# A change to a kernel

A Trainium2 kernel in raw Bass. Each change is traced through the code before it is run; then its result is given, and at the end why.

## The inputs

From the reference program:

~~~python
D_MODEL = 1024
BATCH = 1
SEQ = 2048
DEPTH = 1
GRID_W = 64
HEAD_DIM = 64
N_Q_HEADS = 8
N_KV_HEADS = 2
Q_PER_KV = N_Q_HEADS // N_KV_HEADS
ATTN_WIDTH = N_Q_HEADS * HEAD_DIM
KV_WIDTH = N_KV_HEADS * HEAD_DIM
N_FOURIER_GROUPS = 4
FOURIER_GROUP_DIM = 128
FOURIER_WIDTH = N_FOURIER_GROUPS * FOURIER_GROUP_DIM
IN_WIDTH = ATTN_WIDTH + 2 * KV_WIDTH + FOURIER_WIDTH + 2 * D_MODEL
ROPE_THETA = 10000.0
ROPE_PAIRS_PER_AXIS = HEAD_DIM // 4
Q_BLOCK = 128
D_FF = 2816
CONV_WIDTH = 3
NORM_EPS = 1e-6
kernel_name = "hybrid_gqa_fnet_convffn_block"
_drawn_inputs = setup_inputs
def setup_inputs(seed: int = 0) -> dict:
    key = jax.random.key(seed)
    ks = jax.random.split(key, 19)
    L = DEPTH
    def nrm(k, shape, scale):
        return jax.random.normal(k, shape, jnp.float32) * scale
    return {
        "x": nrm(ks[0], (BATCH, SEQ, D_MODEL), 1.0),
        "c": nrm(ks[1], (BATCH, D_MODEL), 1.0),
        "w_ada": nrm(ks[2], (L, D_MODEL, 6 * D_MODEL), 0.5 * D_MODEL ** -0.5),
        "b_ada": nrm(ks[3], (L, 6 * D_MODEL), 0.01),
        "mix_pre_g": 1.0 + nrm(ks[4], (L, D_MODEL), 0.02),
        "w_in": nrm(ks[5], (L, D_MODEL, IN_WIDTH), D_MODEL ** -0.5),
        "q_norm_g": 1.0 + nrm(ks[6], (L, HEAD_DIM), 0.02),
        "k_norm_g": 1.0 + nrm(ks[7], (L, HEAD_DIM), 0.02),
        "b_gate": nrm(ks[8], (L, 2 * D_MODEL), 0.01),
        "w_attn_branch": nrm(ks[9], (L, ATTN_WIDTH, D_MODEL), ATTN_WIDTH ** -0.5),
        "w_fourier_branch": nrm(ks[10], (L, FOURIER_WIDTH, D_MODEL), FOURIER_WIDTH ** -0.5),
        "w_out": nrm(ks[11], (L, D_MODEL, D_MODEL), D_MODEL ** -0.5),
        "mix_post_g": 1.0 + nrm(ks[12], (L, D_MODEL), 0.02),
        "ffn_pre_g": 1.0 + nrm(ks[13], (L, D_MODEL), 0.02),
        "w_up": nrm(ks[14], (L, D_MODEL, 2 * D_FF), D_MODEL ** -0.5),
        "conv_w": nrm(ks[15], (L, CONV_WIDTH, 2 * D_FF), CONV_WIDTH ** -0.5),
        "conv_b": nrm(ks[16], (L, 2 * D_FF), 0.01),
        "w_down": nrm(ks[17], (L, D_FF, D_MODEL), D_FF ** -0.5),
        "ffn_post_g": 1.0 + nrm(ks[18], (L, D_MODEL), 0.02),
    }
def setup_inputs(seed=0):
    import zlib
    import numpy as np
    out = dict(_drawn_inputs(seed))
    spreads = {}
    factors = {'b_ada': 3.787,
     'mix_pre_g': 8.0,
     'q_norm_g': 8.0,
     'k_norm_g': 8.0,
     'b_gate': 38.752,
     'mix_post_g': 8.0,
     'ffn_pre_g': 19.392,
     'conv_b': 40.302,
     'ffn_post_g': 33.136}
    for name, (base, spread) in spreads.items():
        noise = np.random.default_rng([zlib.crc32(name.encode()), seed]).standard_normal(out[name].shape)
        drawn = base * np.exp(spread * noise) if base else spread * noise
        out[name] = __import__('jax').numpy.asarray(drawn.astype(out[name].dtype))
    for name, factor in factors.items():
        out[name] = (out[name] * factor).astype(out[name].dtype)
    return out
~~~

## The kernel

This version passes the check below. Parts that the changes do not touch are left out, as marked.

~~~python
import math
from contextlib import ExitStack
import numpy as np
import concourse.bass as bass
from concourse import mybir
F32 = mybir.dt.float32
F32R = mybir.dt.float32r
ALU = mybir.AluOpType
ACT = mybir.ActivationFunctionType
AX = mybir.AxisListType
P = 128
D = 1024
S = 2048
# ... lines 14 to 16 left out
NB = S // BLK
HD = 64
NH = 8
NQC = NH * HD // P
NKV = 2
NG = 4
# ... lines 23 to 29 left out
K1 = N1 // 2 + 1
# ... lines 31 to 41 left out
    def sem(self, name):
        handle = self.ctx.enter_context(self.nc.semaphore(f"{self.tag}_{name}"))
        self.sem_nums.append(handle.num)
        return handle
# ... lines 46 to 58 left out
            def _(sp):
                sp.dma_start(ident[:], ident_d).then_inc(loaded, 16)
                sp.wait_ge(loaded, 16)
            @block.vector
            def _(dve):
                dve.memset(ones[:], 1.0)
        return loaded.num
class Ada:
    KINDS = ("shift", "scale", "gate")
    def __init__(self, r, slots, parts, c_act, w_ada, b_cols, b_ada, pre_g, post_g, ones, mod, gate_rows):
# ... lines 69 to 74 left out
        self.gains = r.sb("ada_gains", [P, 2, KD])
# ... lines 76 to 84 left out
    def load_small(self, sp):
        sp.dma_start(self.bias[:], self.b_cols).then_inc(self.s_small, 16)
        sp.dma_start(self.gains[:], self.pre_g).then_inc(self.s_small, 16)
    def load(self, sp, i, first=0, last=KD):
# ... lines 89 to 94 left out
    def load_row(self, sp, i):
        part = self.parts[i]
        before = self.gates.index(part)
        if before:
            sp.wait_ge(self.s_out, 16 * before)
        sp.dma_start(self.brow[:], self.b_ada[:, part * D:(part + 1) * D].broadcast_to([P, D])).then_inc(self.s_row, 16)
        j = part // 3
# ... lines 102 to 117 left out
    def over_partitions(self, pe, i):
        pe.wait_ge(self.s_acc, KD * (i + 1))
        acc = self.acc[:, i % 2, :]
        if self.parts[i] % 3 == 2:
            if self.gates.index(self.parts[i]):
# ... lines 123 to 131 left out
    def finish(self, dve, i):
        part = self.parts[i]
        j, kind = part // 3, self.KINDS[part % 3]
        dve.wait_ge(self.s_sum, i + 1)
        if kind == "gate":
            dve.wait_ge(self.s_row, 32 * (self.gates.index(part) + 1))
# ... lines 138 to 142 left out
        dst = self.mod[:, 2 * j + 1, :] if kind == "shift" else self.col[:]
        dve.tensor_tensor(dst, self.ps_col[:, KD * i:KD * (i + 1)], self.bias[:, part * KD:(part + 1) * KD], ALU.add)\
            .then_inc(self.s_fin, 1)
        if kind == "scale":
            dve.wait_ge(self.s_fin, 2 * i + 1)
            dve.scalar_tensor_tensor(self.mod[:, 2 * j, :], self.col[:], 1.0, self.gains[:, j, :], ALU.add, ALU.mult)\
# ... lines 149 to 151 left out
def norm_phase(nc, tag, x_d, nblocks, ident, scale, shift, hT_hi, hT_lo, make_ada=None, c_d=None, c_act=None,
# ... lines 153 to 156 left out
    with Res(nc, tag) as r:
# ... lines 158 to 165 left out
        if make_ada:
            s_c, s_silu = r.sem("c_loaded"), r.sem("silu")
# ... lines 168 to 174 left out
        def low_part(engine, n, done):
            b, k = divmod(n, KD)
            cols = slice(b * BLK, (b + 1) * BLK)
            engine.wait_ge(s_hi, n + 1)
            engine.tensor_tensor(hT_lo[:, k, cols], full[:, n % RING, :], hT_hi[:, k, cols], ALU.subtract).then_inc(done, 1)
        with r.block() as block:
            @block.sync
            def _(sp):
                def load_x(b):
                    if b >= 2:
                        sp.wait_ge(s_tr, (b - 1) * KD)
                    for j in range(TB):
                        sp.dma_start(x[b % 2][:, j, :], x_d[b * TB + j]).then_inc(s_x[b % 2][j], 16)
                if make_ada:
                    sp.dma_start(c_raw[:], c_d).then_inc(s_c, 16)
                    ada.load(sp, 0, 0, 4)
                    load_x(0)
                    ada.load(sp, 0, 4)
                    ada.load_small(sp)
                    ada.load(sp, 1)
                else:
                    load_x(0)
                if wu:
                    for j in range(2):
                        wu.load(sp, 0, j)
                for b in range(1, nblocks):
                    load_x(b)
            @block.scalar
            def _(act):
# ... lines 204 to 212 left out
                if make_ada:
                    act.wait_ge(s_c, 16)
# ... lines 215 to 264 left out
            def _(pool):
                for n in range(nblocks * KD):
                    if n % KD not in ON_DVE:
                        low_part(pool, n, s_lo_pool)
            @block.tensor
            def _(pe):
                if make_ada:
                    ada.over_partitions(pe, 0)
                for b in range(nblocks):
                    pe.wait_ge(s_xn, (b + 1) * TB)
                    for k in range(KD):
                        n = b * KD + k
                        if make_ada and n == RING:
                            ada.over_partitions(pe, 1)
                        if n >= RING:
                            pe.wait_ge(s_full, n - RING + 1)
                        for j in range(TB):
                            m = pe.transpose(ps[:, n % RING, j * P:(j + 1) * P], x[b % 2][:, j, k * P:(k + 1) * P], ident[:])
                        m.then_inc(s_tr, 1)
def f_phase(nc, w_f, hT_hi, hT_lo, f_d, make_ada):
    with Res(nc, "fin") as r:
# ... lines 286 to 296 left out
        with r.block() as block:
            @block.sync
            def _(sp):
                for k in range(KD):
                    if k >= WS:
                        sp.wait_ge(s_lo, k - WS + 1)
                    sp.dma_start(w_st[:, k % WS, :], w_f[k]).then_inc(s_w[k % WS], 16)
                ada.load_small(sp)
                for i in range(4):
                    ada.load(sp, i)
                    if ada.parts[i] in ada.gates:
                        ada.load_row(sp, i)
                        ada.store_row(sp, i)
                sp.wait_ge(ada.s_out, 32)
                for i in range(4):
                    sp.wait_ge(s_out[i], 16 * NT // 4)
            @block.vector
            def _(dve):
                for k in range(KD):
                    dve.wait_ge(s_w[k % WS], 16 * (k // WS + 1))
                    dve.tensor_copy(w_hi[:, k, :], w_st[:, k % WS, :]).then_inc(s_hi, 1)
                    dve.wait_ge(s_hi, k + 1)
                    dve.tensor_tensor(w_lo[:, k, :], w_st[:, k % WS, :], w_hi[:, k, :], ALU.subtract).then_inc(s_lo, 1)
                for i in range(4):
                    ada.accumulate(dve, i)
                    ada.finish(dve, i)
            @block.scalar
            def _(act):
                for t in range(NT):
                    act.wait_ge(s_mm, t + 1)
                    if t >= 4:
                        act.wait_ge(s_out[t % 4], 16 * (t // 4))
                    act.activation(out[:, t % 4, :], ps[:, t % 4, :], ACT.Copy).then_inc(s_ev, 1)
                    act.wait_ge(s_ev, t + 1)
                    act.dma_start(f_d[t], out[:, t % 4, :]).then_inc(s_out[t % 4], 16)
            @block.tensor
            def _(pe):
                for t in range(NT):
                    if t in ADA_AT:
                        ada.over_partitions(pe, ADA_AT.index(t))
                    if t >= 4:
                        pe.wait_ge(s_ev, t - 3)
                    for k in range(KD):
                        if t == 0:
                            pe.wait_ge(s_lo, k + 1)
                        cols = slice(t * P, (t + 1) * P)
                        m = product3(pe, ps[:, t % 4, :], hT_hi[:, k, cols], hT_lo[:, k, cols],
                                     w_hi[:, k, :], w_lo[:, k, :], k == 0, k == KD - 1)
                    m.then_inc(s_mm, 1)
def proj_phase(nc, w_z, hT_hi, hT_lo, b_gate, qk_g, rope_cos, rope_sin, swap_d, head_mean_d, ident, f_d, qkv_d, gates_d,
               z_d, kv_d):
    NQKV = NQC + 2
    C1, C2, C3 = (math.cos(2 * math.pi * n / N1) for n in (1, 2, 3))
# ... lines 350 to 353 left out
    with Res(nc, "proj") as r:
# ... lines 355 to 359 left out
        cos, sin = side[:, 0, :], side[:, 1, :]
        bg = r.sb("bg", [P, 2 * KD])
        gains = r.sb("gains", [P, NQC + 1])
        v_st = r.sb("v_st", [P, BLK])
        swap, head_mean = v_st[:, 0:P], v_st[:, P:2 * P]
# ... lines 365 to 368 left out
        z, eo, z_hi, z_lo = (side[:, a, :].rearrange("p (n c) -> p n c", n=N1) for a in range(4))
        z_hi, z_lo = z_hi.bitcast(F32R), z_lo.bitcast(F32R)
        k_st = r.sb("k_st", [P, NKV, BLK])
        kv = r.sb("kv", [P, NKV, 2, BLK], F32R)
# ... lines 373 to 375 left out
        s_c, s_eps, s_bcol = r.sem("consts"), r.sem("eps_written"), r.sem("bias_at_hand")
        s_w = [r.sem(f"w_loaded{i}") for i in range(2)]
        s_hi, s_lo, s_mm, s_zg, s_ms, s_std, s_rot, s_out, s_rope = (
            r.sem(n) for n in ("w_hi_made", "w_lo_made", "products", "zg_sq", "mean_swap", "root", "rotated", "v_or_gate", "rope"))
        s_f, s_dft, s_z, s_zst = (r.sem(n) for n in ("f_loaded", "dft_steps", "z_split", "z_stored"))
        s_k, s_v, s_tr, s_kv, s_kvst = (r.sem(n) for n in ("k_loaded", "v_loaded", "v_turned", "kv_steps", "kv_stored"))
        s_st = [r.pool_dma_sem(f"stored{n}") for n in range(NB)]
# ... lines 383 to 395 stand in the diff
                        sp.wait_ge(s_lo, 2 * i + u + 1)
                        load(2 * i + u + 2, u)
                def load_f(g):
                    src = f_d.rearrange("t p c -> p t c")[:, :, bass.ds(g * P, P)]
                    sp.dma_start(z, src).then_inc(s_f, 16)
                def load_kv(g):
                    cols = bass.ds(g * BLK, BLK)
                    sp.dma_start(v_st[:], qkv_d[NQC + 1][:, cols]).then_inc(s_v, 16)
                    for a in range(NKV):
                        for half in range(2):
                            sp.dma_start(k_st[half * HD:(half + 1) * HD, a, :],
                                         qkv_d[NQC, a * HD:(a + 1) * HD][:, cols]).then_inc(s_k, 16)
                def store_kv(g):
                    sp.wait_ge(s_kv, KVS * (g + 1))
                    for a in range(NKV):
                        sp.dma_start(kv_d[a][:, :, bass.ds(g * BLK, BLK)], kv[:, a].bitcast(F32)).then_inc(s_kvst, 16)
# ... lines 412 to 416 left out
                def body(g, first, last):
                    for j in range(PER):
# ... lines 419 to 424 left out
                        if j == 2:
                            sp.wait_ge(s_z, 2 * (g + 1))
                            for part, src in enumerate((z_hi, z_lo)):
                                at = z_d[part, bass.ds(g, 1)].rearrange("o p c -> (o p) c")
                                sp.dma_start(at, side[:, 2 + part, :]).then_inc(s_zst, 16)
# ... lines 430 to 437 left out
                sp.wait_ge(s_kvst, 16 * NKV * NG)
            @block.gpsimd
            def _(pool):
                with pool.Fori(0, NQC + 1) as c:
                    for n in range(NB):
                        pool.wait_ge(s_rot, 4 * c + n + 1)
                        pool.dma_start(qkv_d[bass.ds(c, 1), :, n * BLK:(n + 1) * BLK], out[:, n, :]).then_inc(s_st[n], 16)
                for n in range(NB):
                    pool.wait_ge(s_out, n + 1)
                    pool.dma_start(qkv_d[NQC + 1, :, n * BLK:(n + 1) * BLK], out[:, n, :]).then_inc(s_st[n], 16)
                with pool.Fori(0, 2 * KD) as g:
                    for n in range(NB):
                        pool.wait_ge(s_out, 4 * g + 4 + n + 1)
                        pool.dma_start(gates_d[n, bass.ds(g, 1), :, :], out[:, n, :]).then_inc(s_st[n], 16)
                for n in range(NB):
                    pool.wait_ge(s_st[n], 16 * NC)
            @block.scalar
            def _(act):
# ... lines 456 to 464 left out
                act.wait_ge(s_c, 16 * 6)
                act.wait_ge(s_eps, 1)
                for c in range(NQC + 1):
# ... lines 468 to 470 left out
                    for n in range(NB):
# ... lines 472 to 474 left out
                        act.activation(zg[:, n % 2, :], ps[:, n, :], ACT.Copy, scale=gains[:, c:c + 1])
# ... lines 476 to 489 left out
                with act.Fori(0, KD - 1) as i:
                    for u in range(2):
                        next_hi(2 * i + NQKV + u, i + NQKV // 2, u)
                        act.activation(bcol[:, u:u + 1], bg[:, bass.ds(2 * i + u, 1)], ACT.Copy).then_inc(s_bcol, 1)
# ... lines 494 to 496 left out
                chunk_out(NC - 2, ACT.Sigmoid, bias=bg[:, 2 * KD - 2:2 * KD - 1])
                chunk_out(NC - 1, ACT.Sigmoid, bias=bg[:, 2 * KD - 1:2 * KD])
            @block.vector
            def _(dve):
# ... lines 501 to 505 left out
                dve.wait_ge(s_c, 16 * 6)
                for c in range(NQC + 1):
                    lo_part(c + 1, (c + 1) % 2)
                    for n in range(NB):
# ... lines 510 to 515 left out
                        dve.tensor_tensor(rc, ps_sw[:, n % 2, :], sin[:, cols], ALU.mult).then_inc(s_rope, 1)
                        dve.tensor_tensor(zc, zc, cos[:, cols], ALU.mult).then_inc(s_rope, 1)
# ... lines 518 to 538 left out
                (p1, q1), (p2, q2), (p3, q3) = pq[1:]
# ... lines 540 to 573 left out
                def dft_odd_im():
                    axpy(u, C2, q2, o(4))
                    axpy(v, C2, q2, o(4), ALU.subtract)
# ... lines 577 to 586 left out
                def split_z(first):
                    if not first:
                        dve.wait_ge(s_zst, 32 * group)
                    dve.tensor_copy(z_hi, z).then_inc(s_z, 1)
                    dve.wait_ge(s_z, 2 * group + 1)
                    dve.tensor_tensor(z_lo, z, z_hi, ALU.subtract).then_inc(s_z, 1)
                def split_kv(g, first):
                    src = ps_sw[:, 0, :].rearrange("p (t a d) -> p a t d", a=NKV, d=HD)
                    dve.wait_ge(s_tr, g + 1)
                    dve.wait_ge(s_k, 64 * (g + 1))
                    if not first:
                        dve.wait_ge(s_kvst, 16 * NKV * g)
                    for a in range(NKV):
                        at = kv[:, a, 1, :].rearrange("p (t c) -> p t c", c=P)
                        dve.tensor_copy(at[:, :, 0:HD], src[:, a]).then_inc(s_kv, 1)
                        dve.tensor_copy(kv[:, a, 0, :], k_st[:, a, :]).then_inc(s_kv, 1)
                        dve.wait_ge(s_kv, KVS * g + 4 * a + 2)
                        dve.tensor_tensor(at[:, :, HD:P], src[:, a], at[:, :, 0:HD], ALU.subtract).then_inc(s_kv, 1)
                        dve.tensor_tensor(kv[HD:P, a, 0, :], k_st[HD:P, a, :], kv[HD:P, a, 0, :], ALU.subtract)\
                            .then_inc(s_kv, 1)
                def quarter(g, first):
                    nonlocal group, n
                    group, n = g, 0
                    for j, work in enumerate((dft_even, dft_odd_re, dft_odd_im, lambda: split_kv(g, first))):
# ... lines 611 to 619 left out
            @block.tensor
            def _(pe):
                def block_products(n, u):
                    for k in range(KD):
                        m = product3(pe, ps[:, n, :], w_hi[u][:, k, :], w_lo[u][:, k, :],
                                     hT_hi[:, k, n * BLK:(n + 1) * BLK], hT_lo[:, k, n * BLK:(n + 1) * BLK],
# ... lines 626 to 637 stand in the diff
                        if c:
                            pe.wait_ge(s_zg, 4 * (c - 1) + n + 1)
                        if c <= NQC and n >= 2:
                            rope_products(c, n - 2)
                        if c and n < 2:
                            rope_products(c - 1, n + 2)
# ... lines 644 to 666 left out
def fourier_phase(nc, head0, z_d, t_pos, t_chan, qkv_d, kv_d, ident, yT_d):
    with Res(nc, "fft") as r:
        z_hi, z_lo = (r.sb(n, [P, 2, N1, P], F32R) for n in ("z_hi", "z_lo"))
        tp_st = r.sb("tp_st", [P, K1, 3 * P])
        tp_hi, tp_lo = (r.sb(n, [P, K1, 3 * P], F32R) for n in ("tp_hi", "tp_lo"))
        tc_st = r.sb("tc_st", [P, 3 * P])
        tc_hi, tc_lo = (r.sb(n, [P, 3 * P], F32R) for n in ("tc_hi", "tc_lo"))
        g_hi, g_lo = (r.sb(n, [P, 2, 2, K1, P], F32R) for n in ("g_hi", "g_lo"))
        yT = r.sb("yT", [P, 2, S])
# ... lines 676 to 682 stand in the diff
            r.sem(n) for n in ("tc_loaded", "table_steps", "g", "g_hi_made", "g_lo_made", "y", "y_copied"))
        NBK = (K1 + 1) // 2
        PIECES = [(0, 3, False), (3, 3, False), (6, 3, False), (1, 4, True), (5, 3, True)]
        NY = len(PIECES)
        steps = [("G", 0, k) for k in range(K1)]
        for g in range(1, NG):
# ... lines 689 to 694 stand in the diff
        def width(b):
            return min(2, K1 - 2 * b)
        with r.block() as block:
            @block.sync
            def _(sp):
# ... lines 700 to 708 stand in the diff
                for k in range(0, K1, 3):
                    sp.dma_start(tp_st[:, k:k + 3, :], t_pos[:, k:k + 3, :]).then_inc(s_tp[k // 3], 16)
# ... lines 711 to 720 stand in the diff
                for g in range(NG):
# ... lines 722 to 727 stand in the diff
            @block.scalar
            def _(act):
                def high_part(g, b):
                    act.wait_ge(s_g, NBK * g + b + 1)
                    if g >= 2:
                        act.wait_ge(s_y, NY * (g - 1))
                    m = width(b)
                    act.activation(g_hi[:, g % 2, :, 2 * b:2 * b + m, :].rearrange("p c k m -> p k c m"),
                                   ps_g[:, (NBK * g + b) % 2, 0:m * 2 * P].rearrange("p (k c m) -> p k c m", k=m, c=2),
                                   ACT.Copy).then_inc(s_ghi, 1)
                def copy_y(g, j):
                    kk, m, mirrored = PIECES[j]
                    at = yT[:, g % 2, :].rearrange("p (k2 k1) -> p k1 k2", k1=N1)
                    act.wait_ge(s_y, NY * g + j + 1)
                    if g >= 2:
                        act.wait_ge(s_out[g % 2], 16 * (g // 2))
                    src = ps_y[:, (NY * g + j) % 4, 0:m * P].rearrange("p (k m) -> p k m", k=m)
                    dst = at[:, kk:kk + m, :]
                    if mirrored:
                        dst = at[:, N1 - kk - m + 1:N1 - kk + 1, :][:, ::-1, ::-1]
                    act.activation(dst, src, ACT.Copy).then_inc(s_yev, 1)
                for kind, g, i in steps:
                    if kind == "Y":
# ... lines 751 to 756 stand in the diff
                    dve.tensor_copy(hi, src).then_inc(s_tabs, 1)
                    dve.wait_ge(s_tabs, 2 * n + 1)
                    dve.tensor_tensor(lo, src, hi, ALU.subtract).then_inc(s_tabs, 1)
                def split_q(piece):
                    cols = slice(piece * BLK, (piece + 1) * BLK)
                    dve.tensor_copy(head0.q1[:, cols], head0.q_st[:, cols]).then_inc(head0.s_q1, 1)
                    dve.wait_ge(head0.s_q1, piece + 1)
                    dve.tensor_tensor(head0.q2[0:HD, cols], head0.q_st[0:HD, cols], head0.q1[0:HD, cols], ALU.subtract)\
                        .then_inc(head0.s_q2, 1)
# ... lines 766 to 770 left out
                                      ps_g[:, c % 2, 0:m * 2 * P].rearrange("p (k c m) -> p k c m", k=m, c=2),
                                      g_hi[:, g % 2, :, 2 * b:2 * b + m, :].rearrange("p c k m -> p k c m"),
                                      ALU.subtract).then_inc(s_glo, 1)
                def read_max(m):
                    dve.wait_ge(head0.s_m, m + 1)
                    dve.tensor_reduce(head0.mx[:, m:m + 1], ps_m[:, m % 2, :], AX.X, ALU.max).then_inc(head0.s_mr, 1)
# ... lines 777 to 787 stand in the diff
                        read_max(m)
# ... lines 789 to 796 stand in the diff
                dve.wait_ge(head0.s_mt, 1)
                dve.tensor_scalar(head0.mrow[:], ps_m[0:NT, 0, 0:P], -1.0, None, ALU.mult).then_inc(head0.s_mc, 1)
            @block.tensor
# ... lines 800 to 807 stand in the diff
                        pe.wait_ge(s_tabs, 2 * k + 2)
                    at = ps_g[:, c % 2, (k % 2) * 2 * P:(k % 2 + 1) * 2 * P]
                    imag = 0 < k < K1 - 1
                    q = product3(pe, at, z_hi[:, g % 2, k, :], z_lo[:, g % 2, k, :], tp_hi[:, k, P:3 * P],
                                 tp_lo[:, k, P:3 * P], True, not imag)
                    if imag:
                        q = product3(pe, at, z_hi[:, g % 2, 8 + k, :], z_lo[:, g % 2, 8 + k, :], tp_hi[:, k, 0:2 * P],
                                     tp_lo[:, k, 0:2 * P], False, True)
                    if k % 2 or k == K1 - 1:
                        q.then_inc(s_g, 1)
                def y_products(g, j):
# ... lines 819 to 822 left out
                    if n == 0:
                        pe.wait_ge(s_tabs, 2 * K1 + 2)
                    if n >= 4:
                        pe.wait_ge(s_yev, n - 3)
                    sine = slice(2 * P, 3 * P) if mirrored else slice(P, 2 * P)
                    at = ps_y[:, n % 4, 0:m * P]
                    product3(pe, at, tc_hi[:, 0:P], tc_lo[:, 0:P], g_hi[:, g % 2, 0, kk:kk + m, :],
                             g_lo[:, g % 2, 0, kk:kk + m, :], True, False)
                    product3(pe, at, tc_hi[:, sine], tc_lo[:, sine], g_hi[:, g % 2, 1, kk:kk + m, :],
                             g_lo[:, g % 2, 1, kk:kk + m, :], False, True).then_inc(s_y, 1)
# ... lines 833 to 839 stand in the diff
                        pe.wait_ge(head0.s_mr, m - 1)
                    pe.matmul(ps_m[:, m % 2, :], head0.q1[:, tile * P:(tile + 1) * P],
                              head0.kmax[:, 0, quarter * BLK:(quarter + 1) * BLK], start=True, stop=True)\
                        .then_inc(head0.s_m, 1)
                for n, (kind, g, i) in enumerate(steps):
                    (g_products if kind == "G" else y_products)(g, i)
                    for m in maxima[n]:
# ... lines 847 to 853 stand in the diff
        self.kmax = r.sb("kmax", [P, NKV, S], F32R)
# ... lines 855 to 861 stand in the diff
        self.s_m, self.s_mr, self.s_m2 = r.sem("max_scores"), r.sem("max_read"), r.sem("max_of_row")
        self.s_mt, self.s_mc = r.sem("max_turned"), r.sem("max_row")
def load_q(sp, head0, qkv_d, h):
    for half in range(2):
        src = qkv_d[h // 2, (h % 2) * HD:(h % 2 + 1) * HD, :]
        sp.dma_start(head0.q_st[half * HD:(half + 1) * HD, :], src).then_inc(head0.s_q, 16)
def load_kv(sp, head0, slot, u, kv_d, g):
    sp.dma_start(slot[:, 0:2, :].bitcast(F32), kv_d[g]).then_inc(head0.s_kv[u], 16)
    sp.dma_start(slot[0:HD, 2, :].bitcast(F32), kv_d[g, 0:HD, 0, :]).then_inc(head0.s_kv[u], 16)
# ... lines 871 to 882 stand in the diff
    ST = NB * KP
    LAG = 4
    LO_LAG = 2
    FIRST, LAST = 1, 27
    subs = [[] for _ in range(ST)]
    for m in range(NM):
        subs[FIRST + m * (LAST + 1 - FIRST) // NM].append(m)
    SPLIT = [0, 5, 11, 17]
    SCALE = HD ** -0.5
    with Res(nc, "att") as r:
        kmax, q_st, mx, mx2, mrow = head0.kmax, head0.q_st, head0.mx, head0.mx2, head0.mrow
        kv = [head0.kv, r.sb("kv1", [P, 3, S], F32R)]
        q1 = [head0.q1, r.sb("q1_1", [P, S], F32R)]
        q2 = [head0.q2, r.sb("q2_1", [P, S], F32R)]
# ... lines 897 to 907 left out
        s_q, s_kv, s_zero, s_q1, s_q2 = head0.s_q, head0.s_kv, head0.s_zero, head0.s_q1, head0.s_q2
# ... lines 909 to 914 left out
        def wait_low(engine, h, s):
# ... lines 916 to 918 left out
            if kp == KP - 1:
                engine.wait_ge(s_lo_pool, NB * h + qb + 1)
            else:
                engine.wait_ge(s_lo, KA * (NB * h + qb) + kp + 1)
        with r.block() as block:
            @block.sync
            def _(sp):
                def store(h, qb, first=False):
                    sp.wait_ge(s_oc, NB * h + qb + 1)
                    at = o_d[:, bass.ds(h, 1), :, qb * BLK:(qb + 1) * BLK]
                    for half in range(2):
                        sp.dma_start(at[half:half + 1].rearrange("a h d q -> (a h d) q"),
                                     o_sb[half * HD:(half + 1) * HD, qb % 2, :]).then_inc(s_st[qb % 2], 16)
# ... lines 932 to 934 left out
                def body(h, u, is_first, has_next):
                    if has_next:
                        if not is_first:
                            sp.wait_ge(s_pv, ST * h)
                        load_kv(sp, head0, kv[1 - u], 1 - u, kv_d, (h + 1) * NKV // NH)
# ... lines 940 to 946 left out
                    if has_next:
                        place_row(sp, head0, h + 1, q2[1 - u], 1 - u)
# ... lines 949 to 955 left out
            def _(act):
# ... lines 957 to 983 left out
                def split_q_hi(h, u, piece):
                    cols = slice(piece * BLK, (piece + 1) * BLK)
                    if piece == 0:
                        act.wait_ge(s_q, 32 * (h + 1))
# ... lines 988 to 990 left out
                def body(h, u, first_head=False, has_next=True):
                    for s in range(ST):
                        if has_next and s in SPLIT:
                            split_q_hi(h + 1, 1 - u, SPLIT.index(s))
# ... lines 995 to 1014 left out
            def _(pool):
                def body(h, first_head):
                    for qb in range(NB):
                        for kp in range(1, KA):
                            s = qb * KP + kp
                            n = KA * (NB * h + qb)
                            pool.wait_ge(s_exp, ST * h + s + 1)
                            if kp == 1:
                                if not (first_head and qb < 2):
                                    pool.wait_ge(s_sum, NB * h + qb - 1)
                                pool.tensor_tensor(acc[:, qb % 2, :], prob[:, (s - 1) % 8, :], prob[:, s % 8, :],
                                                   ALU.add).then_inc(s_add, 1)
                            else:
                                pool.wait_ge(s_add, n + kp - 1)
                                pool.tensor_tensor(acc[:, qb % 2, :], acc[:, qb % 2, :], prob[:, s % 8, :],
                                                   ALU.add).then_inc(s_add, 1)
                        pool.wait_ge(s_add, n + KA - 1)
                        pool.tensor_tensor(acc[:, qb % 2, 0:BLK], acc[:, qb % 2, 0:BLK], acc[:, qb % 2, BLK:2 * BLK],
                                           ALU.add).then_inc(s_add, 1)
                        s = qb * KP + KP - 1
                        pool.wait_ge(s_hi, ST * h + s + 1)
                        pool.tensor_tensor(prob_lo[:, s % 4, :], prob[:, s % 8, :], prob_hi[:, s % 4, :], ALU.subtract)\
                            .then_inc(s_lo_pool, 1)
                body(0, True)
                with pool.Fori(1, NH) as h:
                    body(h, False)
            @block.vector
            def _(dve):
                def split_q_lo(h, u, piece):
                    cols = slice(piece * BLK, (piece + 1) * BLK)
                    dve.wait_ge(s_q1, NB * h + piece + 1)
                    dve.tensor_tensor(q2[u][0:HD, cols], q_st[0:HD, cols], q1[u][0:HD, cols], ALU.subtract)\
# ... lines 1047 to 1063 left out
                def body(h, u, first_head, has_next):
                    for s in range(ST):
                        if has_next and s == 0:
                            dve.wait_ge(s_q, 32 * (h + 2))
# ... lines 1068 to 1076 left out
                        if has_next:
                            if s in SPLIT:
                                split_q_lo(h + 1, 1 - u, SPLIT.index(s))
# ... lines 1080 to 1085 left out
                constant_rows(dve, head0, kv[1], q2[1], 1)
# ... lines 1087 to 1097 left out
            def _(pe):
                def scores(h, u, s):
# ... lines 1100 to 1104 left out
                    for j in range(2):
                        keys = slice((2 * kp + j) * P, (2 * kp + j + 1) * P)
                        at = ps_s[:, s % 2, j * BLK:(j + 1) * BLK]
                        pe.matmul(at, kv[u][:, 0, keys], q1[u][:, cols], start=True, stop=False)
                        m = pe.matmul(at, kv[u][:, 2, keys], q2[u][:, cols], start=False, stop=True)
                    m.then_inc(s_s, 1)
                def maxima(h, u, m, g):
# ... lines 1112 to 1115 left out
                    pe.matmul(ps_m[:, m % 2, :], q1[u][:, tile * P:(tile + 1) * P],
                              kmax[:, g, quarter * BLK:(quarter + 1) * BLK], start=True, stop=True).then_inc(s_m, 1)
# ... lines 1118 to 1121 left out
                def pv(h, u, s):
# ... lines 1123 to 1128 left out
                    for j in range(2):
                        t = 2 * kp + j
                        v = kv[u][:, 1, t * P:(t + 1) * P]
                        for part, src in enumerate((prob_hi, prob_lo)):
                            m = pe.matmul(ps_o[:], v, src[:, s % 4, j * BLK:(j + 1) * BLK],
                                          start=t == 0 and part == 0, stop=t == NT - 1 and part == 1)
                    m.then_inc(s_pv, 1)
                def row_sum(h, qb, s):
# ... lines 1137 to 1145 left out
                    for j in range(2):
                        for part, src in enumerate((prob_hi, prob_lo)):
                            m = pe.matmul(ps_r[:], ones_r[:], src[:, s % 4, j * BLK:(j + 1) * BLK], start=False,
                                          stop=j == 1 and part == 1)
                    m.then_inc(s_sum, 1)
                def body(i, u, has_next, first_head=False):
# ... lines 1152 to 1155 left out
                    g = ((h + 1) * NKV // NH) if isinstance(h, int) else bass.ds((h + 1) // (NH // NKV), 1)
# ... lines 1157 to 1180 left out
def merge_phase(nc, x_d, w_branch, w_out_d, o_d, sums_d, rec_d, yT_d, gates_d, gate_rows, x1_d, first_sem, kept):
# ... lines 1182 to 1184 left out
    with Res(nc, "merge") as r:
# ... lines 1186 to 1212 left out
        with r.block() as block:
            @block.sync
            def _(sp):
                def load_w(src, i, u, first):
                    if not first:
                        sp.wait_ge(s_wlo, 2 * i + u - 1)
                    sp.dma_start(w_st[:, u, :], src).then_inc(s_w[u], 16)
# ... lines 1220 to 1223 left out
                def load_o(b, second=st_b):
# ... lines 1225 to 1227 left out
                    for half, dst in ((0, st_a), (1, second)):
                        for t in range(2):
                            src = o_d[half].rearrange("(c t) d s -> t d c s", t=2)[t][:, :, cols]
                            sp.dma_start(dst[t * HD:(t + 1) * HD, :, :], src).then_inc(s_o, 16)
                def load_rec(b, dst):
                    for t in range(2):
                        src = rec_d.rearrange("(c t) s -> t c s", t=2)[t:t + 1, :, bass.ds(b * BLK, BLK)]
                        sp.dma_start(dst[t * HD:(t + 1) * HD, :, :], src.broadcast_to([HD, KB, BLK])).then_inc(s_rb, 16)
# ... lines 1236 to 1285 left out
            def _(pool):
                with pool.Fori(0, NB) as b:
                    for j in range(TB):
                        pool.wait_ge(s_x1, TB * b + j + 1)
                        pool.dma_start(x1_d[bass.ds(TB * b + j, 1), :, :].rearrange("o p d -> (o p) d"), x1[:, j % 2, :])\
                            .then_inc(s_st[j % 2], 16)
                for i in range(2):
                    pool.wait_ge(s_st[i], 16 * NT // 2)
            @block.scalar
            def _(act):
                def hi_part(dst, i, u):
                    act.wait_ge(s_w[u], 16 * i + 16)
                    act.activation(dst, w_st[:, u, :], ACT.Copy).then_inc(s_whi, 1)
# ... lines 1299 to 1326 left out
            def _(dve):
                def branch_lo(b, m):
                    piece = KD * b + m
                    dve.wait_ge(s_whi, piece + 1)
# ... lines 1331 to 1346 left out
                def split_acts(b, part):
                    n = AS * b
                    if part == 1:
# ... lines 1350 to 1357 left out
                    if part == 2:
# ... lines 1359 to 1529 left out
            def _(pool):
                pool.memset(y[:], 0.0).then_inc(s_init, 1)
                pool.memset(u[:, :, 0:2], 0.0).then_inc(s_init, 1)
                pool.memset(u[:, :, HALF + 2:HALF + 3], 0.0).then_inc(s_init, 1)
                def kept_columns(p, v):
                    if half == 0:
                        pool.wait_ge(s_glo, p + 1)
                    elif not isinstance(p, int):
                        pool.wait_ge(s_dn, tiles * (p - 1))
                    for kept, whole in ((gc_hi, g_hi), (gc_lo, g_lo)):
                        kept = kept[:, bass.ds(p, 1), :].rearrange("p o c -> p (o c)")
                        if half == 0:
                            m = pool.tensor_copy(kept, whole[:, v, HALF:HALF + G0])
                        else:
                            m = pool.tensor_copy(whole[:, v, 0:G0], kept)
                    m.then_inc(s_gc, 1)
                kept_columns(0, 0)
                kept_columns(1, 1)
                with pool.Fori(1, NP // 2) as i:
                    for v in range(2):
                        kept_columns(2 * i + v, v)
                for t in range(tiles):
                    pool.wait_ge(s_n, t + 1)
                    pool.wait_ge(s_x[t % 3], 16 * (t // 3 + 1))
                    pool.tensor_tensor(y[:, t, :], y[:, t, :], x1[t % 3], ALU.add).then_inc(s_o, 1)
# ... lines 1555 to 1701 left out
def program(nc, x, c, w_ada, b_cols, b_ada, pre_g, post_g, w_f, w_z, b_gate, qk_g, w_branch, w_out, w_up, conv, w_dn,
            t_pos, t_chan, rope_cos, rope_sin, swap, head_mean, ident_d, out, scratch_kind="Internal"):
# ... lines 1704 to 1710 left out
    z_d = scratch("z", [2, NG, P, N1 * P])
    kv_d = scratch("kv", [NKV, P, 2, S])
    o_d = scratch("o", [2, NH, HD, S])
# ... lines 1714 to 1716 left out
    with Res(nc, "keep") as keep:
# ... lines 1718 to 1724 left out
        with Res(nc, "h1") as h1:
# ... lines 1726 to 1729 left out
            kept = proj_phase(nc, w_z, h_hi, h_lo, b_gate, qk_g, rope_cos, rope_sin, swap, head_mean, ident, f_d,
                              qkv_d, gates_d, z_d, kv_d)
        with Res(nc, "head0") as shared:
            head0 = Head0(shared)
            fourier_phase(nc, head0, z_d, t_pos, t_chan, qkv_d, kv_d, ident, yT_d)
            attention_phase(nc, head0, qkv_d, kv_d, ident, ones, o_d, sums_d)
# ... lines 1736 to 1746 left out
def tables():
    n2, k2 = np.arange(P)[:, None], np.arange(P)[None, :]
    pos = np.empty((K1, P, 3, P))
    for k1 in range(K1):
        a = 2 * np.pi * ((n2 * (k1 + N1 * k2)) % S) / S
        pos[k1, :, 0], pos[k1, :, 1], pos[k1, :, 2] = np.sin(a), np.cos(a), -np.sin(a)
    a = 2 * np.pi * ((n2 * k2) % P) / P
    chan = np.stack([np.cos(a), np.sin(a), -np.sin(a)], 1) / math.sqrt(S * P)
    grid_w, pairs = 64, HD // 4
# ... lines 1756 to 1760 left out
    swap = np.zeros((P, P))
    swap[np.arange(P) ^ 1, np.arange(P)] = 1.0
    head_mean = np.kron(np.eye(2), np.full((HD, HD), 1.0 / HD))
    made = {"t_pos": pos.transpose(1, 0, 2, 3).reshape(P, K1, 3 * P), "t_chan": chan.reshape(P, 3 * P), "rope_cos": np.cos(ang),
            "rope_sin": sign * np.sin(ang), "swap": swap, "head_mean": head_mean, "ident_d": np.eye(P)}
    return {k: np.ascontiguousarray(v.astype(np.float32)) for k, v in made.items()}
def layouts(a):
    w_in = a["w_in"][0].reshape(KD, P, -1)
    o1 = NH * HD
    o3 = o1 + 2 * NKV * HD
# ... lines 1771 to 1778 left out
    bga, bgf = by_channel(a["b_gate"][0, :D]), by_channel(a["b_gate"][0, D:])
# ... lines 1780 to 1785 left out
    laid = {
# ... lines 1787 to 1795 left out
        "b_gate": np.stack([bga, bgf], 2).reshape(P, 2 * KD),
        "qk_g": np.stack([q_g] * NQC + [k_g], 1),
# ... lines 1798 to 1815 left out
~~~

## The check

Each version is built for the chip and then run in the instruction-level simulator with its race detector on. The run must end, and the outputs must be finite and agree with the reference within bounds. A version can fail by a data race, a semaphore race, a deadlock, NaN or inf, wrong values, a read of memory that it has not written, or a refusal by the build. The simulator fills memory that was never written with NaN and refuses most reads of bytes that still belong to an earlier tile. The race detector takes semaphore waits and drains, with what follows from them, as order. Queue order serves between TensorE's matmuls and transposes, except in the row-tile case below; on another engine it does not order a compute instruction's write after an earlier compute instruction's read, whatever the distance. It also counts as data races, when nothing orders them, two engines on one PSUM bank and 32-partition quadrant, reads included; two matmuls from different row tiles of one tiling mode into one bank and quadrant; and two Pool instructions in which different Q7 cores both read or both write the same 16 partitions, the cores being counted from each operand's start partition. A wait on an engine's compute instruction covers its earlier compute instructions. Most reads of SBUF or PSUM bytes last written under another tensor's name are refused, padding included.

## Change 1, to the kernel above

~~~diff
--- before.py
+++ after.py
@@ -383,13 +383,13 @@
         with r.block() as block:
             @block.sync
             def _(sp):
-                for dst, src in ((cos, rope_cos), (sin, rope_sin), (bg[:], b_gate), (gains[:], qk_g), (swap, swap_d),
-                                 (head_mean, head_mean_d)):
-                    sp.dma_start(dst, src).then_inc(s_c, 16)
                 def load(c, u):
                     sp.dma_start(w_st[:, u:u + 1, :, :],
                                  w_z[bass.ds(c, 1), :, :].rearrange("o p (k m) -> p o k m", k=KD)).then_inc(s_w[u], 16)
                 load(0, 0)
+                for dst, src in ((cos, rope_cos), (sin, rope_sin), (bg[:], b_gate), (gains[:], qk_g), (swap, swap_d),
+                                 (head_mean, head_mean_d)):
+                    sp.dma_start(dst, src).then_inc(s_c, 16)
                 load(1, 1)
                 with sp.Fori(0, NQKV // 2) as i:
                     for u in range(2):
@@ -626,12 +626,13 @@
                                      k == 0, k == KD - 1)
                     m.then_inc(s_mm, 1)
                 def rope_products(c, n):
+                    if c == 0 and n == 0:
+                        pe.wait_ge(s_c, 16 * 6)
                     pe.wait_ge(s_zg, 4 * c + n + 1)
                     if c or n >= 2:
                         pe.wait_ge(s_rot, 4 * c + n - 1)
                     pe.matmul(ps_sw[:, n % 2, :], swap, zg[:, n % 2, :], start=True, stop=True)
                     pe.matmul(ps_ms[:, n % 2, :], head_mean, sq[:, n % 2, :], start=True, stop=True).then_inc(s_ms, 1)
-                pe.wait_ge(s_c, 16 * 6)
                 for c in range(NQC + 2):
                     pe.wait_ge(s_lo, c + 1)
                     for n in range(NB):
@@ -676,7 +677,7 @@
         ps_g = r.ps("ps_g", [P, 2, BLK])
         ps_y = r.ps("ps_y", [P, 4, BLK])
         ps_m = r.ps("ps_m", [P, 2, BLK])
-        s_z = [r.sem(f"z_loaded{i}") for i in range(2)]
+        s_z = [[r.sem(f"z_loaded{i}_{a}") for a in range(2)] for i in range(2)]
         s_out = [r.sem(f"y_stored{i}") for i in range(2)]
         s_tp = [r.sem(f"tp_loaded{i}") for i in range(K1 // 3)]
         s_tc, s_tabs, s_g, s_ghi, s_glo, s_y, s_yev = (
@@ -689,6 +690,7 @@
             steps += [("G", g, k) for k in range(K1)] + [("Y", g - 1, j) for j in range(NY)]
         steps += [("Y", NG - 1, j) for j in range(NY)]
         FIRST = 6
+        SPLIT = [4, 8, 14, 20]
         maxima = [[] for _ in steps]
         for m in range(NM):
             maxima[FIRST + m * (len(steps) - 2 - FIRST) // NM].append(m)
@@ -700,9 +702,11 @@
                 def load_z(g):
                     if g >= 2:
                         sp.wait_ge(s_g, NBK * (g - 1))
-                    for part, dst in enumerate((z_hi, z_lo)):
-                        sp.dma_start(dst[:, g % 2, :, :].rearrange("p n c -> p (n c)").bitcast(F32), z_d[part, g])\
-                            .then_inc(s_z[g % 2], 16)
+                    for a in range(2):
+                        for part, dst in enumerate((z_hi, z_lo)):
+                            halves = lambda z: z.rearrange("p (b a n) -> p a b n", a=2, b=2)[:, a]
+                            sp.dma_start(halves(dst[:, g % 2, :, :].rearrange("p n c -> p (n c)").bitcast(F32)),
+                                         halves(z_d[part, g])).then_inc(s_z[g % 2][a], 16)
                 def store_y(g):
                     sp.wait_ge(s_yev, NY * (g + 1))
                     sp.dma_start(yT_d[g], yT[:, g % 2, :]).then_inc(s_out[g % 2], 16)
@@ -711,10 +715,10 @@
                     if k == 0:
                         load_z(0)
                 load_q(sp, head0, qkv_d, 0)
-                sp.dma_start(head0.kmax[:, 0, :].bitcast(F32), kv_d[0, :, 0, :]).then_inc(head0.s_km, 16)
+                sp.dma_start(head0.kmax[:, 0, :].bitcast(F32), kv_d[0, :, 0, :]).then_inc(head0.s_km[0], 16)
                 sp.dma_start(tc_st[:], t_chan).then_inc(s_tc, 16)
                 load_z(1)
-                sp.dma_start(head0.kmax[:, 1, :].bitcast(F32), kv_d[1, :, 0, :]).then_inc(head0.s_km, 16)
+                sp.dma_start(head0.kmax[:, 1, :].bitcast(F32), kv_d[1, :, 0, :]).then_inc(head0.s_km[1], 16)
                 load_kv(sp, head0, head0.kv, 0, kv_d, 0)
                 sp.wait_ge(head0.s_q2, NB)
                 load_q(sp, head0, qkv_d, 1)
@@ -722,6 +726,7 @@
                     if g + 2 < NG:
                         load_z(g + 2)
                     store_y(g)
+                sp.wait_ge(head0.s_zero, 3)
                 place_row(sp, head0, 0, head0.q2, 0)
                 for i in range(2):
                     sp.wait_ge(s_out[i], 16 * NG // 2)
@@ -751,6 +756,9 @@
                         copy_y(g, i)
                     elif i % 2 or i == K1 - 1:
                         high_part(g, i // 2)
+            @block.gpsimd
+            def _(pool):
+                constant_rows(pool, head0, head0.kv, head0.q2, 0)
             @block.vector
             def _(dve):
                 def split_table(n, hi, lo, src):
@@ -777,11 +785,6 @@
                 for k in range(K1):
                     dve.wait_ge(s_tp[k // 3], 16)
                     split_table(k, tp_hi[:, k, :], tp_lo[:, k, :], tp_st[:, k, :])
-                dve.wait_ge(head0.s_q, 32)
-                for piece in range(NB):
-                    split_q(piece)
-                dve.wait_ge(s_tc, 16)
-                split_table(K1, tc_hi[:], tc_lo[:], tc_st[:])
                 behind = None
                 for n, (kind, g, i) in enumerate(steps):
                     for m in maxima[n]:
@@ -789,8 +792,13 @@
                     if behind is not None:
                         low_part(*behind)
                     behind = (g, i // 2) if kind == "G" and (i % 2 or i == K1 - 1) else None
-                    if n == FIRST:
-                        constant_rows(dve, head0, head0.kv, head0.q2, 0)
+                    if n in SPLIT:
+                        if n == SPLIT[0]:
+                            dve.wait_ge(head0.s_q, 32)
+                        split_q(SPLIT.index(n))
+                    if n == K1:
+                        dve.wait_ge(s_tc, 16)
+                        split_table(K1, tc_hi[:], tc_lo[:], tc_st[:])
                 dve.wait_ge(head0.s_mr, NM)
                 dve.tensor_reduce(head0.mx2[:], head0.mx[:].rearrange("p (t a) -> p t a", a=NB), AX.X, ALU.max)\
                     .then_inc(head0.s_m2, 1)
@@ -800,8 +808,8 @@
             def _(pe):
                 def g_products(g, k):
                     c = NBK * g + k // 2
-                    if k == 0:
-                        pe.wait_ge(s_z[g % 2], 32 * (g // 2 + 1))
+                    if k in (0, 4):
+                        pe.wait_ge(s_z[g % 2][k // 4], 32 * (g // 2 + 1))
                     if k % 2 == 0 and c >= 2:
                         pe.wait_ge(s_glo, c - 1)
                     if g == 0:
@@ -833,7 +841,7 @@
                 def max_scores(m):
                     tile, quarter = divmod(m, NB)
                     if m == 0:
-                        pe.wait_ge(head0.s_km, 16)
+                        pe.wait_ge(head0.s_km[0], 16)
                     if quarter == 0 and tile % (NT // NB) == 0:
                         pe.wait_ge(head0.s_q1, tile // (NT // NB) + 1)
                     if m >= 2:
@@ -847,7 +855,7 @@
                         max_scores(m)
                 pe.wait_ge(head0.s_m2, 1)
                 pe.transpose(ps_m[0:NT, 0, 0:P], head0.mx2[:], ident[:]).then_inc(head0.s_mt, 1)
-                pe.wait_ge(head0.s_km, 16 * NKV)
+                pe.wait_ge(head0.s_km[1], 16)
 class Head0:
     def __init__(self, r):
         self.kv = r.sb("kv", [P, 3, S], F32R)
@@ -855,7 +863,8 @@
         self.q_st = r.sb("q_st", [P, S])
         self.q1, self.q2 = r.sb("q1", [P, S], F32R), r.sb("q2", [P, S], F32R)
         self.mx, self.mx2, self.mrow = r.sb("mx", [P, NM]), r.sb("mx2", [P, NT]), r.sb("mrow", [NT, P], F32R)
-        self.s_q, self.s_km, self.s_zero = r.sem("q_loaded"), r.sem("kmax_loaded"), r.sem("constant_rows")
+        self.s_q, self.s_zero = r.sem("q_loaded"), r.sem("constant_rows")
+        self.s_km = [r.sem(f"kmax_loaded{g}") for g in range(NKV)]
         self.s_kv = [r.sem(f"kv_loaded{i}") for i in range(2)]
         self.s_row = [r.sem(f"row_placed{i}") for i in range(2)]
         self.s_q1, self.s_q2 = r.sem("q1_made"), r.sem("q2_made")
@@ -871,12 +880,12 @@
 def place_row(sp, head0, h, q2, u):
     sp.wait_ge(head0.s_mc, h + 1)
     sp.dma_start(q2[HD:HD + 1, :].bitcast(F32), head0.mrow[:].bitcast(F32)).then_inc(head0.s_row[u], 16)
-def constant_rows(dve, head0, kv, q2, u):
-    dve.memset(q2[HD:P, :].bitcast(F32), 0.0).then_inc(head0.s_zero, 1)
-    dve.memset(kv[HD:P, 2, :].bitcast(F32), 0.0).then_inc(head0.s_zero, 1)
-    dve.wait_ge(head0.s_zero, 3 * u + 2)
-    dve.memset(kv[HD:HD + 1, 2, :].bitcast(F32), 1.0).then_inc(head0.s_zero, 1)
-    dve.wait_ge(head0.s_zero, 3 * u + 3)
+def constant_rows(engine, head0, kv, q2, u):
+    engine.memset(q2[HD:P, :].bitcast(F32), 0.0).then_inc(head0.s_zero, 1)
+    engine.memset(kv[HD:P, 2, :].bitcast(F32), 0.0).then_inc(head0.s_zero, 1)
+    engine.wait_ge(head0.s_zero, 3 * u + 2)
+    engine.memset(kv[HD:HD + 1, 2, :].bitcast(F32), 1.0).then_inc(head0.s_zero, 1)
+    engine.wait_ge(head0.s_zero, 3 * u + 3)
 def attention_phase(nc, head0, qkv_d, kv_d, ident, ones, o_d, sums_d):
     KP = NT // 2
     KA = KP - 1
~~~

### Trace

1. Hunks in order.
 - proj SP: `load(0, 0)` is issued before the six constant loads on `s_c`.
 - proj PE: `pe.wait_ge(s_c, 16 * 6)` moves into `rope_products` for c == 0, n == 0.
 - fourier `s_z` becomes `[slot][half]`.
 - `SPLIT = [4, 8, 14, 20]` is new.
 - `load_z` makes four DMAs, two per half.
 - `s_km` becomes one semaphore per key head, in the SP increments, `max_scores` and the final PE wait.
 - SP gains `wait_ge(head0.s_zero, 3)` before `place_row`.
 - A gpsimd block runs `constant_rows`, which leaves DVE.
 - DVE's `split_q` and the `tc` split move into the step loop.
 - `g_products` waits at k 0 and 4.
 - `constant_rows` takes any engine.

2. Does proj still order its constants? ACT and DVE keep `wait_ge(s_c, 16 * 6)`. The six loads still give 96. On PE, `swap` and `head_mean` are read only in `rope_products`. The loop first calls it at c = 0, n = 2 as `rope_products(0, 0)`, where the new condition holds, so all later calls follow that wait. `block_products` reads only weights and hT, guarded by `s_lo`. `load(0, 0)` writes `w_st` slot 0 and the constants write other tensors. No constant load depends on the weights, so nothing can cycle.

3. Which columns does each half carry? N1 = 16, so a row has 2048 columns, and `(b a n)` with a = b = 2 gives n = 512, four k1 blocks.
 - Half a = 0 holds blocks 0..3 (b = 0) and 8..11 (b = 1).
 - Half a = 1 holds 4..7 and 12..15.
 - PE at k = 0 reads block 0; k = 1..3 read 1..3 and 8+k = 9..11; all lie in half 0.
 - k = 4..7 read 4..7 and 12..15, half 1, after `s_z[g % 2][1]`.
 - k = 8 is `K1 - 1`, so `imag` is false and only block 8 is read, which is in half 0.
 The four DMAs cover everything once. Each side is [128, 2, 512] with partition as dim 0 and later steps inside the row, which the Trainium skill's DMA page requires. Two 2 KiB runs per partition are far from the descriptor limit.

4. Can the z waits be met by the wrong increments? Each group adds 2 × 16 = 32 to each of its semaphores. g = 0 waits 32 and g = 2 waits 64. `load_z(2)` waits `s_g` ≥ 5, whose fifth increment is on k = 8 of group 0, after both waits of that group. So group 2 cannot feed group 0's wait, nor overwrite slot 0 early. Group 3 waits `s_g` ≥ 10 likewise. Both DMAs of a semaphore are counted in the full threshold.

5. `s_km`: `kmax[:, 0]` gives `s_km[0]` 16, waited at m == 0; `kmax[:, 1]` gives `s_km[1]` 16, waited at the end of PE. The fourier matmuls read only `kmax[:, 0, ...]`. Attention's printed alias line does not name `s_km`.

6. Is the late split early enough for PE? K1 = 9, NBK = 5. Steps: G0 is 0..8, G1 9..17, Y0 18..22, G2 23..31, and so on, 56 in all. With NM = 64, the maximum m stands at step 6 + 48m//64. Thus m = 0, 1 are at 6; 2 at 7; 3 at 8; 4, 5 at 9; 16 at 18; 32 at 30; 48 at 42. PE needs `s_q1` 1, 2, 3, 4 at m = 0, 16, 32, 48. DVE makes the pieces at its steps 4, 8, 14, 20, each before the step that reads the matching maximum.

7. Does the interleave deadlock? In each trip DVE does its reads of maxima, then `low_part` of the previous pair, then the split.
 - PE step 4, c = 2, needs `s_glo` 1, made by DVE in trip 2.
 - PE step 6, c = 3, needs `s_glo` 2, made in trip 4 before piece 0. Then m = 0 needs piece 0, made in the same trip.
 - PE step 8, c = 4, needs 3, made in trip 6 after `read_max(0)` and `read_max(1)`, which PE step 6 feeds.
 - PE step 9, c = 5, needs 4, made in trip 8 after `read_max(3)`, fed by PE step 8.
 - `max_scores(5)` at step 9 needs `s_mr` 4, which read 3 of trip 8 gives.
 - Trip 4 waits `s_q` 32 from `load_q(..., 0)`; trip 9 waits `s_tc` from the load before `load_z(1)`. SP has issued both with no wait in front.

8. SP now stops at `wait_ge(head0.s_q2, NB)` until DVE trip 20. Before that, PE must reach step 20. It needs groups 0 and 1 of z, issued earlier, and the channel table. Y0 begins at step 18 and waits `s_tabs` 20; tables 0..8 give 18, and the trip 9 split gives 19 and 20, its inner wait being 2·9+1 = 19. `s_yev` first binds at step 22, on ACT's copy of Y0's first piece, which needs no store. The first step needing SP again is 23, G2; after trip 20, SP goes on to `load_z(2)`. Lines 819 to 822 are left out, but group 0's `low_part` is finished in trip 9, well before Y0. Later, ACT's g = 2 copy waits `s_out[0]` 16, from `store_y(0)`, which needs only Y0's copies. No cycle appears.

9. Is `q_st` reloaded under a reader? `load_q(..., 1)` follows `s_q2` = 4, and each increment follows the copy and subtraction of its piece. The split itself waits `s_q1` piece + 1 between copy and subtraction. The head 1 increments of `s_q` come after DVE's only fourier wait at 32.

10. Are the Pool memsets legal and ordered? They are fp32 SBUF writes; the GPSIMD page lists memset. `q2[64:128]` is disjoint from `split_q`'s `q2[0:64]`. `kv[64:128, 2]` is disjoint from `load_kv`, which writes indices 0:2 and `slot[0:HD, 2, :]`. The overlapping third memset, on partition 64, follows `wait_ge(s_zero, 2)`, after both earlier ones; 3·0+2 = 2 fits. All three start at partition 64, so the same core serves it. Pool has nothing else in this block, and no PSUM operand is used.

11. Does the removed DVE order matter to `place_row`? It writes `q2[64:65]`, which the first memset also writes. Formerly `s_mc` from DVE covered the memset; now it does not, but `sp.wait_ge(head0.s_zero, 3)` stands directly before. No fourier matmul reads `q2` or head0's `kv`. In attention, DVE's `constant_rows(..., 1)` waits 5 and 6, on top of Pool's settled 3; Pool waited 3 itself before leaving its block. The code of `r.block()`'s end is left out; the crossing from block to block rests on it.

12. Space: no tensor grows, and three semaphores are added. The total of semaphores cannot be formed, and the growth is small.

13. Weighing: no fault was found. The riskiest new access is SP's row DMA into `q2` against the Pool memset, closed by `sp.wait_ge(head0.s_zero, 3)`; next comes block 8 + k in the halved z load, closed by the `(b a n)` split. What remains is in the unprinted attention waits. The forecast is that the version passes.

Verdict before the run: it passes the check (chance of passing: 90 in 100).

### Result

The version passed the check.

## Why change 1 passed

A near version failed with a semaphore race:

~~~text
SemaphoreRace: PE (I-4610) waits for semaphore $180 head0_kmax_loaded >= 16, which can be met by SP (I-4187) (incremented it to 16) and also by SP (I-4193) (incremented it to 32): on hardware the wait may pass after either.
~~~

From that version to this one:

~~~diff
--- before.py
+++ after.py
@@ -716,8 +716,8 @@
                         load_z(0)
                 load_q(sp, head0, qkv_d, 0)
-                sp.dma_start(head0.kmax[:, 0, :].bitcast(F32), kv_d[0, :, 0, :]).then_inc(head0.s_km, 16)
+                sp.dma_start(head0.kmax[:, 0, :].bitcast(F32), kv_d[0, :, 0, :]).then_inc(head0.s_km[0], 16)
                 sp.dma_start(tc_st[:], t_chan).then_inc(s_tc, 16)
                 load_z(1)
-                sp.dma_start(head0.kmax[:, 1, :].bitcast(F32), kv_d[1, :, 0, :]).then_inc(head0.s_km, 16)
+                sp.dma_start(head0.kmax[:, 1, :].bitcast(F32), kv_d[1, :, 0, :]).then_inc(head0.s_km[1], 16)
                 load_kv(sp, head0, head0.kv, 0, kv_d, 0)
                 sp.wait_ge(head0.s_q2, NB)
@@ -727,4 +727,5 @@
                         load_z(g + 2)
                     store_y(g)
+                sp.wait_ge(head0.s_zero, 3)
                 place_row(sp, head0, 0, head0.q2, 0)
                 for i in range(2):
@@ -808,6 +809,6 @@
                 def g_products(g, k):
                     c = NBK * g + k // 2
-                    if k % 4 == 0:
-                        pe.wait_ge(s_z[g % 2][min(k // 4, 1)], 32 * (g // 2 + 1))
+                    if k in (0, 4):
+                        pe.wait_ge(s_z[g % 2][k // 4], 32 * (g // 2 + 1))
                     if k % 2 == 0 and c >= 2:
                         pe.wait_ge(s_glo, c - 1)
@@ -841,5 +842,5 @@
                     tile, quarter = divmod(m, NB)
                     if m == 0:
-                        pe.wait_ge(head0.s_km, 16)
+                        pe.wait_ge(head0.s_km[0], 16)
                     if quarter == 0 and tile % (NT // NB) == 0:
                         pe.wait_ge(head0.s_q1, tile // (NT // NB) + 1)
@@ -855,5 +856,5 @@
                 pe.wait_ge(head0.s_m2, 1)
                 pe.transpose(ps_m[0:NT, 0, 0:P], head0.mx2[:], ident[:]).then_inc(head0.s_mt, 1)
-                pe.wait_ge(head0.s_km, 16 * NKV)
+                pe.wait_ge(head0.s_km[1], 16)
 class Head0:
     def __init__(self, r):
@@ -863,5 +864,6 @@
         self.q1, self.q2 = r.sb("q1", [P, S], F32R), r.sb("q2", [P, S], F32R)
         self.mx, self.mx2, self.mrow = r.sb("mx", [P, NM]), r.sb("mx2", [P, NT]), r.sb("mrow", [NT, P], F32R)
-        self.s_q, self.s_km, self.s_zero = r.sem("q_loaded"), r.sem("kmax_loaded"), r.sem("constant_rows")
+        self.s_q, self.s_zero = r.sem("q_loaded"), r.sem("constant_rows")
+        self.s_km = [r.sem(f"kmax_loaded{g}") for g in range(NKV)]
         self.s_kv = [r.sem(f"kv_loaded{i}") for i in range(2)]
         self.s_row = [r.sem(f"row_placed{i}") for i in range(2)]
~~~

The easiest break is PE's first maximum, which reads `kmax[:, 0, ...]`. SP issues both `kmax` loads with no wait between them.

In the near version both loads raised one semaphore, and the message says `head0_kmax_loaded >= 16` can be met by the increment to 16 and by the one to 32. The deciding rule: an increment that can meet a wait in place of the increments that it counted must be ordered after the wait or after those increments; SP's second `kmax` increment is ordered after neither. The Trainium skill's DMA page agrees: two DMAs in flight on one semaphore can fill the count together before the first has landed.

Here `s_km[0]` has one increment, waited by `pe.wait_ge(head0.s_km[0], 16)`, and `s_km[1]` has one, waited at PE's end. Each threshold is the full count of a single DMA.

The shared semaphore also stood in the passing kernel. There DVE waited `s_q` and `s_tc` before the step loop, and PE's wait for `s_glo` 1 at step 4 put the m == 0 wait behind both. Likely what follows from those waits kept the checker quiet; this change moves those waits into the loop.

The trace in hindsight. The forecast was right. Step 5 decided it: one load and a threshold of 16 for each `s_km` entry. It stated this without naming the hazard of a shared semaphore, and the last step ranked the `q2` row DMA and the z halves as riskiest instead. The step positions, `s_glo`, `s_tabs` and `s_g` counts recount correctly. The result settles, for the simulator, the interleave in steps 6 to 8 and the step 11 crossing into attention. Steps 8 and 11 rested partly on left-out lines.

To carry over. When a change moves waits that delayed a consumer, check each semaphore shared by several unordered DMAs whose consumer waits for less than the full total; give each such load its own semaphore.
